# A change to a kernel

A Trainium2 kernel in raw Bass for eight cores. Each change is traced through the code before it is run; then its result is given, and at the end why.

## The inputs

From the reference program:

~~~python
D_MODEL = 1024
BATCH = 1
SEQ = 1024
DEPTH = 2
DEC_BATCH = 8
DEC_SEQ = 4
PAST_LEN = 2048
PAGE_SIZE = 128
D_MIX = D_MODEL
D_A = D_MIX // 2
HEAD_A = 64
N_HEADS_A = D_A // HEAD_A
LORA_W = 64
LORA_A = 64
LORA_G = 128
D_A_PROJ = 3 * D_A + LORA_W + LORA_A + LORA_G
SPLITS_A = (D_A, 2 * D_A, 3 * D_A, 3 * D_A + LORA_W, 3 * D_A + LORA_W + LORA_A)
D_B = D_MIX - D_A
S5_GROUP = 16
N_GROUPS_B = D_B // S5_GROUP
S5_STATE = 64
D_IN_AB = D_A_PROJ + D_B
HEAD_C = 128
HALF_C = HEAD_C // 2
N_HEADS_C = D_MIX // HEAD_C
SCALE_C = HALF_C ** -0.5
Q_BLOCK = 128
D_FF = 4 * D_MODEL
RMS_EPS = 1e-6
GN_EPS = 64e-5
DECAY_SCALE = math.exp(-0.5)
LAMBDA_INIT = 0.8 - 0.6 * math.exp(-0.3 * 1)
NEG_INF = -1e30
F32 = jnp.float32
kernel_name = 'hybrid_rwkv7_s5_diffattn_decoder_step'
~~~

The reference program's inputs, by name, type and shape, before any split over the cores:

~~~text
x_prompt: float32 [1, 1024, 1024]
x_sample: float32 [8, 4, 1024]
state_shift: float32 [8, 1792]
state_wkv: float32 [8, 8, 64, 64]
state_ssm_re: float32 [8, 32, 64]
state_ssm_im: float32 [8, 32, 64]
cache_k: float32 [160, 128, 8, 128]
cache_v: float32 [160, 128, 8, 128]
page_table: int32 [8, 16]
c_prompt: float32 [1, 1024]
c_sample: float32 [8, 1024]
norm_mix: float32 [2, 1024]
norm_mlp: float32 [2, 1024]
norm_f: float32 [1024]
w_ada: float32 [2, 1024, 6144]
b_ada: float32 [2, 6144]
w_out: float32 [2, 1024, 1024]
w_up: float32 [2, 1024, 4096]
w_down: float32 [2, 4096, 1024]
w_in_ab: float32 [1024, 2304]
rwkv_mu: float32 [1792]
rwkv_w0: float32 [512]
rwkv_w_up: float32 [64, 512]
rwkv_a0: float32 [512]
rwkv_a_up: float32 [64, 512]
rwkv_g_up: float32 [128, 512]
rwkv_k_k: float32 [512]
rwkv_k_a: float32 [512]
rwkv_r_k: float32 [8, 64]
rwkv_lnx_w: float32 [512]
rwkv_lnx_b: float32 [512]
s5_lam_re: float32 [32, 64]
s5_lam_im: float32 [32, 64]
s5_log_dt: float32 [32]
s5_b_re: float32 [32, 64, 16]
s5_b_im: float32 [32, 64, 16]
s5_c_re: float32 [32, 16, 64]
s5_c_im: float32 [32, 16, 64]
s5_d: float32 [32, 16]
s5_w_glu: float32 [512, 512]
s5_b_glu: float32 [512]
diff_w_qkv: float32 [1024, 3072]
diff_lq1: float32 [64]
diff_lk1: float32 [64]
diff_lq2: float32 [64]
diff_lk2: float32 [64]
diff_subln: float32 [128]
~~~

## The kernel

This version passes the check below. Parts that the changes do not touch are left out, as marked.

~~~python
import math
from contextlib import ExitStack
import numpy as np
import concourse.bass as bass
from concourse import mybir
F32 = mybir.dt.float32
I32 = mybir.dt.int32
F32R = mybir.dt.float32r
ALU = mybir.AluOpType
ACT = mybir.ActivationFunctionType
AX = mybir.AxisListType
P = 128
D = 1024
KT = D // P
CORES = 8
TP, NB, TS = 1024, 1, 4
NS = NB * TS
T = TP + NS
ND = NB + 1
# ... lines 20 to 29 left out
N_G, G_CH = 32, 16
# ... lines 31 to 34 left out
UW = P + 2 * NB
# ... lines 36 to 46 left out
for _name, _rows in (("norm_mix", 16), ("norm_mlp", 16), ("norm_f", 8), ("rwkv_mu", 14), ("rwkv_w0", 4),
                     ("rwkv_a0", 4), ("rwkv_k_k", 4), ("rwkv_k_a", 4), ("rwkv_r_k", 4), ("rwkv_lnx_w", 4),
                     ("rwkv_lnx_b", 4), ("s5_b_glu", 4), ("diff_subln", 1)):
    VEC[_name] = (sum(n for _, n in VEC.values()), _rows)
N_VEC = sum(n for _, n in VEC.values())
SH_M, SC_M, G_M, SH_F, SC_F, G_F = range(0, 48, 8)
N_ADA, ADA_FIRST = 48, 8
ADA_PAIR, ADA_S5_FIRST, ADA_S5_LAST = 6, 5, 3
ADA_S5 = range(N_ADA - ADA_S5_FIRST - ADA_S5_LAST, N_ADA)
AT_IN = ADA_FIRST
AT_U0 = AT_IN + 1 + 2 * N_PAIR + ADA_S5[0] - ADA_FIRST
AT_U = (AT_U0, AT_U0 + 3)
AT_ADA_S5 = [AT_U0 + 1, AT_U0 + 2] + [AT_U0 + 4 + i for i in range(len(ADA_S5) - 2)]
# ... lines 60 to 68 left out
def ada_batch(j):
    first = ADA_FIRST + j * ADA_PAIR
    return range(first, first + ADA_PAIR if j < N_PAIR - 1 else ADA_S5[0])
# ... lines 72 to 80 left out
def at_ada(n):
    if n in ADA_S5:
        return AT_ADA_S5[n - ADA_S5[0]]
    return n if n < ADA_FIRST else AT["ada", n]
# ... lines 85 to 95 left out
    before = [i for i in range(n) if slot_of(i) == slot_of(n)]
    last = before[-1] if before else None
    if n >= SPLIT_END and last < AT_OUT[0]:
        last = SPLIT_END - 1
    return last
def weight_stream(w):
# ... lines 102 to 118 left out
    u, late = dense(w_in, 0, 1792, 2), [ada[n] for n in ADA_S5]
# ... lines 120 to 125 left out
KIND = {step: kind for kind, steps in {
    "start": "step masks gain keep consts cond_sig silu vecs_turned cond_turned condT lam_dots lam_exps xin_turned xin_copied "
             "mod_sums mod_copied mod_turned mod_biased",
# ... lines 129 to 142 left out
    "s5": "scanned paired perm_made shift_turned shout_ready u_done u_copied s5_turned crow_turned crow_copied ut_turned ut_copied toeplitz by_used etx_turned rotated tm_made us_turned us_saved ut_zero "
          "etx_copied ety_turned ety_copied left h_states y_done gelu_done y_turned y_copied s5_states_turned "
          "sfin_rows d_rows dt_exp angles s5_funcs powers input_powers glu_sig glu_used",
# ... lines 146 to 151 left out
class Ledger:
# ... lines 153 to 159 left out
    def sig(self, engine, *steps, by=1):
        name = f"{engine}_{KIND.get(steps[0][0], steps[0][0])}"
# ... lines 162 to 165 left out
    def when(self, *step):
        if self.known is None:
            return self.sem("first_build"), 1
        name, value = self.known[step]
        return self.sem(name), value
    def own(self, engine, step):
        name = f"{engine}_{KIND.get(step[0], step[0])}"
# ... lines 173 to 190 left out
    return ap[:, TP:T].rearrange("p (b q) -> p b q", q=TS)
S5_ROWS = ("LOGDT", "LI", "DT", "AR", "AI", "MAG8", "FR", "FI", "C1", "S1", "A4R", "A4I", "P8C", "P8S", "LR", "DC",
           "TH", "W1", "W2", "W3", "W4")
U64, UI64, U16, NUI64, L16, L32, L64 = range(7)
U4, UI4, U4B, NUI4, L4 = range(5)
U_HALF = L8 + 1
U_UNITS = 2 * U_HALF
# ... lines 198 to 204 stand in the diff
N_HALF, HALF_SLOTS, PREP_LEAD, N_PREP = N_PAIR * TP // HW, 4 * TILE_LAG, 12, 10
POST = dict(zip((7, 8, 9, 10, 11, 19, 20, 21, 22, 23),
                ("mean", "center", "square", "var", "spread", "log", "exp", "norm", "gate", "out")))
POST_LAST = dict(enumerate(POST.values(), 7))
S_TM, S_D2, S_D4, S_D8, S_F, S_L1, S_L2, S_M1, S_M2, S_XY, S_ZQ, S_C0, S_C1 = range(N_STAGE)
N16 = N_PAIR * TS
SAMPLE_FIRST, SAMPLE_STEPS = (N_PAIR - 1) * TILE_LAG * N_TILE + 8, 26
# ... lines 212 to 230 left out
        first, last = (period * j if j else -PREP_LEAD), period * (j + 1) - 2 * ADA_PAIR - 1
# ... lines 232 to 246 left out
    bank, before, last, u = {}, {}, {6: None, 7: None}, 0
# ... lines 248 to 257 left out
def unit_free(unit):
    if unit is None:
        return ("mod_biased", ADA_FIRST - 1)
    return ("mod_biased", unit[1]) if unit[0] == "ada" else ("z_copied" if unit[0] == "z" else "lwa_made", unit[1], unit[2])
# ... lines 262 to 269 left out
class Memory:
    def __init__(self, nc, ctx):
# ... lines 272 to 292 left out
        self.ident, self.mean1, self.bd1 = (sb(n, [P, P]) for n in ("ident", "mean1", "bd1"))
# ... lines 294 to 302 left out
        self.shiftT = sb("shiftT", [P, ZT, NB])
# ... lines 304 to 308 left out
        self.core = sb("core_sb", [P, 1 + CORES])
# ... lines 310 to 314 left out
        self.banks = ctx.enter_context(nc.psum_tensor("banks", [P, 8, 512], F32))
# ... lines 316 to 319 left out
        self.srows = h[0:NB, 2048:2048 + ZT * P]
# ... lines 321 to 335 left out
        self.S, self.S1 = r.take(C64), r.take(C64)
# ... lines 337 to 344 left out
        self.Am, self.RN, self.SQo, self.RV = (r.take(HW) for _ in range(4))
# ... lines 346 to 355 left out
        self.few_lc, self.few_e2, self.few_sq, self.few_rk, self.few_rn, self.few_kn, self.few_bon, self.few_qo, self.few_rv = (
            r.take(N16) for _ in range(9))
# ... lines 358 to 363 left out
        self.few_kr, self.few_ka, self.few_kb = (r.take(2, N16) for _ in range(3))
# ... lines 365 to 376 left out
        self.few_s, self.few_s1, self.few_tt = (r.take(N_PAIR, C64) for _ in range(3))
# ... lines 378 to 380 left out
        self.U = r.take(N_G, L8, G_CH)
        r = Region(work, WORK)
        self.UsA = r.take(N_G, TS, G_CH, parts=NB)
        self.Us4 = r.take(N_G * G_CH, parts=NS)
        self.PWR, self.PWI = r.take(N_G, L8), r.take(N_G, L8)
        self.RPR, self.RPI = r.take(N_G, L8 - 1), r.take(N_G, L8 - 1)
        self.EC, self.ES = r.take(N_G, 17), r.take(N_G, 17)
        self.FC, self.FS = r.take(N_G, 8), r.take(N_G, 8)
# ... lines 389 to 391 left out
        self.BX, self.BY, self.CX, self.CY = (r.take(N_G, G_CH) for _ in range(4))
        r.at = BIG
        self.s5rows = r.take(3, P)
        self.c = {name: r.take(N_G) for name in S5_ROWS}
        assert lora_at <= BIG and BIG + 3 * P + N_G <= lora_at + T
        self.h0 = r.take(2, NB, N_G)
        self.h4, self.hfin = r.take(NB, N_G), r.take(N_G)
        self.rows2 = r.take(4, P)
        self.Hs = r.take(8, NC8 + 1)
        self.us = r.take(2, N_G)
# ... lines 402 to 413 left out
        self.UT = [r.take(8, UW), work[:, 8 * P:8 * P + 8 * UW].rearrange("p (g c) -> p g c", g=8)]
        self.q1, self.carry = r.take(8, G_CH), r.take(8, P)
        self.ETx, self.Tm = r.take(8, P), r.take(8, P)
        self.Yq = work[:, 0:8 * P].rearrange("p (j c) -> p j c", j=8)
        self.Yqs = r.take(4, P, parts=NB)
        r = Region(self.mbuf[:, 4 * T:8 * T], 4 * T)
        self.ETy, self.G1, self.q3 = (r.take(8, P) for _ in range(3))
# ... lines 421 to 452 left out
        self.g_m, self.g_f, self.gn, self.sf = (r.take(KT, TO) for _ in range(4))
# ... lines 454 to 483 left out
        led = Ledger(nc, ctx, known)
# ... lines 485 to 492 left out
def sync_program(nc, block, led, m, a, o):
    sig, when = led.sig, led.when
    @block.sync
    def _(sp):
        stream = weight_stream(a)
        def weights(first, last):
            for n in range(first, last):
# ... lines 500 to 505 left out
                for src, c0, cols in stream[n]:
                    kt = src.shape[0] // P
                    dst = m.slot(n)[:, at:at + kt * cols].rearrange("p (k c) -> p k c", k=kt)
                    sp.dma_start(dst, src[:, c0:c0 + cols].rearrange("(k p) c -> p k c", p=P)) \
                      .then_inc(*sig(f"slot{slot_of(n)}", ("weights_in", n), by=16))
# ... lines 511 to 525 left out
def gpsimd_program(nc, block, led, m, a, o):
    sig, when = led.sig, led.when
    @block.gpsimd
    def _(pool):
# ... lines 530 to 538 left out
        do(nc.gpsimd.memset(m.ident[:, :], 0.0))
        sel(m.ident[:, :], ALU.not_equal, 0, [[-1, P]], 1, fill=1.0)
# ... lines 541 to 574 left out
        dma(m.c["LOGDT"], a["s5_log_dt"].rearrange("(o g) -> o g", o=1).to_broadcast([P, N_G]), ("s5_rows_in",))
# ... lines 576 to 602 left out
        for v, (x, y) in enumerate((("re", "im"), ("im", "re"))):
            k = 8 + v
            pool.wait_ge(*when("crow_turned", k - 4))
            for h, src in enumerate((x, y)):
                pool.dma_start(m.rows2[0:N_G, k % 4, 64 * h:64 * h + 64], a[f"state_ssm_{src}"][0]) \
# ... lines 608 to 611 left out
        for i, who in enumerate(("s", "p")):
            pool.wait_ge(*when("sfin_rows", i))
            for h, n in enumerate(("re", "im")):
                dma(o[f"{who}_ssm_{n}"][0], m.s5rows[0:N_G, i, 64 * h:64 * h + 64], ("s5_out",))
# ... lines 616 to 655 left out
def tensor_program(nc, block, led, m):
    sig, when = led.sig, led.when
    banks = m.banks
    @block.tensor
    def _(pe):
        def mm(out, lhsT, rhs, start=True, stop=True):
            return nc.tensor.matmul(out, lhsT, rhs, start=start, stop=stop)
        def tr(out, in_):
            k = in_.shape[0]
            return nc.tensor.transpose(out, in_, m.ident[0:k, 0:k])
# ... lines 666 to 719 left out
        def dense_tiles(n0, items, src, ready=None):
            for n in range(n0, n0 + items):
                pe.wait_ge(*when("weights_in", n))
# ... lines 723 to 728 left out
        tr(banks[:, 0, 0:N_VEC], m.vrows[0:N_VEC, :])
        tr(banks[:, 0, 128:224], m.brows)
        for k in range(ZT):
            last = tr(banks[:, 2, k * NB:k * NB + NB], m.srows[:, k * P:k * P + P])
        last.then_inc(*sig("pe", ("vecs_turned",)))
        pe.wait_ge(*when("silu"))
        for k in range(KT):
            last = tr(banks[:, 1, k * ND:k * ND + ND], m.crows[:, k * P:k * P + P])
        last.then_inc(*sig("pe", ("cond_turned",)))
        for i, (t0, n) in enumerate(TILES):
            pe.wait_ge(*when("xin", i))
            for half in range(2):
                if i:
                    pe.wait_ge(*when("xin_copied", i - 1, half))
                for q in range(4):
                    k = half * 4 + q
                    last = tr(banks[:, 6 + half, q * P:q * P + n], m.yrow[0:n, i % 8, k * P:k * P + P])
                last.then_inc(*sig("pe", ("xin_turned", i, half)))
        def strip_sums(n, bank):
            for k in range(KT):
                s = slice(32 * (k % 4), 32 * (k % 4) + 32)
                ins = mm(banks[s, bank, 0:256], m.condT[:, k, :], m.wblock(at_ada(n))[:, k, :], k < 4, k >= 4)
            ins.then_inc(*sig("pe", ("mod_sums", n), ("weights_used", at_ada(n))))
        def strip_turn(n, bank):
            pe.wait_ge(*when("mod_copied", n))
            for h in range(2):
                last = mm(banks[:, bank, 256 + h * 16:256 + h * 16 + ND], m.modrow[:, h * P:h * P + P], m.pick[:, :])
            last.then_inc(*sig("pe", ("mod_turned", n)))
        def modulation(first, last):
            for n in range(first, last + 1):
                if n == first and n:
                    pe.wait_ge(*when("mod_biased", n - 1))
                elif n >= first + 2:
                    pe.wait_ge(*when("mod_biased" if n >= first + 3 else "mod_copied", n - 3 if n >= first + 3 else n - 2))
                if n < last:
                    pe.wait_ge(*when("weights_in", at_ada(n)))
                    strip_sums(n, 6 + n % 2)
                if n > first:
                    strip_turn(n - 1, 6 + n % 2)
# ... lines 768 to 781 left out
        def fill(steps):
            for kind, x, n, k in steps:
                unit = fill_unit(kind, x, n)
                bank = BANK[unit]
                if kind == "turn":
                    strip_turn(x, bank)
                elif kind == "ada":
                    pe.wait_ge(*when("weights_in", at_ada(x)))
                    pe.wait_ge(*when(*unit_free(BEFORE[unit])))
                    strip_sums(x, bank)
# ... lines 792 to 795 left out
                else:
                    zi, (t0, t1) = n // 3, CHUNKS[n % 3]
                    item = AT["v" if zi == 2 else "rk", x]
                    if k == 0:
                        pe.wait_ge(*when("weights_in", item))
# ... lines 801 to 805 left out
        def ada(batch):
            for n in batch:
                pe.wait_ge(*when("weights_in", at_ada(n)))
                pe.wait_ge(*when("mod_biased", n - 2 if n > batch[0] else n - 1))
                strip_sums(n, 6 + n % 2)
                if n > batch[0]:
                    strip_turn(n - 1, 6 + (n - 1) % 2)
            strip_turn(batch[-1], 6 + batch[-1] % 2)
# ... lines 814 to 818 left out
        def z_tile(n):
            item, at = ((AT_IN, n * P), (AT["rk", 0], (n - 2) * 1024), (AT["v", 0], 0))[(n >= 2) + (n == 4)]
            w = m.wblock(item)[:, :, at:at + P] if n < 2 else m.wblock(item, P, at)
            if n in (0, 2, 4):
                pe.wait_ge(*when("weights_in", item))
# ... lines 824 to 831 left out
        def u_unit(i):
            half, q = U_ORDER[i]
            n = AT_U[half]
            if i % U_HALF == 0:
                pe.wait_ge(*when("weights_in", n))
# ... lines 837 to 845 left out
        for s, old, new, prep, post, step in slots():
            for tile in (old, new):
                if tile:
                    tensor_rwkv_stage(pe, led, m, mm, tr, *tile)
            tensor_rwkv_around(pe, led, m, mm, prep, post)
            if step is not None:
                tensor_few(pe, led, m, mm, tr, step)
# ... lines 853 to 856 left out
        pe.wait_ge(*when("mod_biased", ada_batch(N_PAIR - 1)[-1]))
        for r in range(3):
            last = tr(banks[:, 6, r * 32:r * 32 + 32], m.s5rows[0:32, r, :])
        last.then_inc(*sig("pe", ("s5_turned",)))
        pe.wait_ge(*when("few_out_copied"))
        for j in range(N_PAIR):
            last = tr(banks[0:C64, 7, j * P:j * P + P], m.SF[:, j, :])
        last.then_inc(*sig("pe", ("states_turned",)))
        for i in range(len(U_IN_POST), U_UNITS):
            u_unit(i)
            if i == U_SHIFT:
# ... lines 868 to 870 left out
                for k in range(ZT):
                    last = tr(banks[0:ND, 4 + k // 4, (k % 4) * P:(k % 4) * P + P], m.lastz[:, k, :])
                last.then_inc(*sig("pe", ("shift_turned",)))
            if U_CROW <= i < U_CROW + 10:
                k = i - U_CROW
                pe.wait_ge(*when("crow_in", k))
                pe.wait_ge(*(when("crow_copied", k - 2) if k >= 2 else when("shout_ready")))
                n_rows = P if k < 8 else N_G
                tr(banks[:, 4 + k % 2, 0:n_rows], m.rows2[0:n_rows, k % 4, :]).then_inc(*sig("pe", ("crow_turned", k)))
            if i - 1 in U_ADA:
                n = ADA_S5[U_ADA.index(i - 1)]
                strip_turn(n, 6 + n % 2)
            if i in U_ADA:
                n = ADA_S5[U_ADA.index(i)]
                pe.wait_ge(*when("weights_in", at_ada(n)))
                pe.wait_ge(*(when("mod_biased", n - 2) if n - 2 in ADA_S5 else when("shout_ready")))
# ... lines 887 to 899 stand in the diff
        for part in range(3):
            pe.wait_ge(*when("y_copied", 3, part))
        pe.wait_ge(*when("weights_in", AT_GLU))
        for ft in range(4):
# ... lines 904 to 915 stand in the diff
        def up(g):
            hid = [x[:, 2 * (g % 2):2 * (g % 2) + 2, :] for x in (m.mhi, m.mlo)]
            split_item(up_item(g), 2, KT, m.hhi, m.hlo, norm_steps(0, 1) if g == 0 else None)
            return hid
        def down(g):
            i = 2 * (g % 2)
# ... lines 922 to 951 left out
        def own_items(n0, items, src, ready):
            for n in range(n0, n0 + items):
                i = n_own[0]
                n_own[0] += 1
                pe.wait_ge(*when("weights_in", n))
# ... lines 957 to 974 left out
        for h in range(KT):
            tr(banks[:, 4 + h // 4, (h % 4) * P:(h % 4) * P + P], m.kown[:, h, 0:OWN])
        for h in range(KT):
            last = tr(banks[0:NS, 6 + h // 4, (h % 4) * P:(h % 4) * P + P], m.kown[:, h, OWN:TO])
# ... lines 979 to 981 left out
        for s in range(H_C + 2):
# ... lines 983 to 991 left out
            for c in range(2):
# ... lines 993 to 995 left out
                if c == 0:
# ... lines 997 to 999 left out
                    for kb in range(8):
                        last = tr(banks[:, 4 + kb // 4, (kb % 4) * P:(kb % 4) * P + P],
# ... lines 1002 to 1010 left out
        tensor_sample_attention(pe, led, m, mm, tr)
# ... lines 1012 to 1023 left out
        for h in range(KT):
            tr(banks[:, h // 4, (h % 4) * P:(h % 4) * P + P], m.ho[:, h, 0:OWN])
        for h in range(KT):
            last = tr(banks[0:NS, 2 + h // 4, (h % 4) * P:(h % 4) * P + P], m.ho[:, h, OWN:TO])
        last.then_inc(*sig("pe", ("y_turned_rows",)))
def tensor_rwkv_stage(pe, led, m, mm, tr, g, stage):
    sig, when = led.sig, led.when
    j, _, cols = place(g)
    banks, p = m.banks, g % 2
# ... lines 1033 to 1036 left out
    us = (2 * p, 2 * p + 1)
    HALF = (slice(0, C64), slice(C64, P))
    units = [(h, ch) for h in range(2) for ch in range(2)]
    def cell(bank, ch, i, n=1):
# ... lines 1041 to 1053 left out
    elif stage == S_D2:
# ... lines 1055 to 1061 left out
        for i, src in enumerate((KA[:, 0, own], KA[:, 1, own], m.Z[:, j % 2, 2, cols], KR0[:, own])):
            last = tr(banks[:, a, i * P:i * P + P], src)
        last.then_inc(*sig("pe", ("tm_turned", g)))
    elif stage == S_D4:
# ... lines 1066 to 1068 left out
        for h, u in enumerate(us):
# ... lines 1070 to 1076 left out
    elif stage == S_D8:
        pe.wait_ge(*when("d4_copied", g))
        pe.wait_ge(*when("d4_copied_t", g))
        for h, u in enumerate(us):
# ... lines 1081 to 1085 left out
    elif stage == S_F:
# ... lines 1087 to 1089 left out
        for h, u in enumerate(us):
# ... lines 1091 to 1095 left out
    elif stage in (S_L1, S_M1):
# ... lines 1097 to 1100 left out
        for h, u in enumerate(us):
# ... lines 1102 to 1106 left out
    elif stage in (S_L2, S_M2):
# ... lines 1108 to 1110 left out
        for h, u in enumerate(us):
# ... lines 1112 to 1114 left out
    elif stage == S_XY:
        pe.wait_ge(*when("f_level", g, 2))
        pe.wait_ge(*when("rhs_ready", g))
        for h, u in enumerate(us):
# ... lines 1119 to 1141 left out
        bank, k = (a, b)[ch], g % N_TILE
# ... lines 1143 to 1153 left out
def tensor_rwkv_around(pe, led, m, mm, prep, post):
    sig, when = led.sig, led.when
# ... lines 1156 to 1158 left out
    if post:
        h, name = post
        j, _, cols = half_place(h)
# ... lines 1162 to 1182 left out
def tensor_few(pe, led, m, mm, tr, step):
    sig, when = led.sig, led.when
    bank = m.banks[:, 7, :]
# ... lines 1186 to 1189 left out
    if step == 1:
# ... lines 1191 to 1195 left out
        for j in range(N_PAIR):
            last = tr(bank[:, 64 + j * C64:64 + j * C64 + C64], m.SOUT[:, 1, j * P:j * P + P])
        last.then_inc(*sig("pe", ("few_sums",)))
    elif step == 5:
        pe.wait_ge(*when("few_ready"))
        for i, src in enumerate((m.few_kb[:, 0, :], m.few_kb[:, 1, :], None, m.few_kr[:, 0, :])):
            last = tr(rows[:, i * P:i * P + P], m.few_v if src is None else src)
# ... lines 1203 to 1250 left out
        pe.wait_ge(*when("few_square"))
        mm(bank[:, 0:N16], m.bd1[:, :], m.few_sq)
        for j in range(N_PAIR):
            last = mm(bank[:, N16 + j * TS:N16 + j * TS + TS], m.lorw[:, 1, j * P:j * P + P], m.sgd[:, TP:T])
        last.then_inc(*sig("pe", ("few_var",)))
    elif step == 24:
        pe.wait_ge(*when("few_mixed"))
# ... lines 1258 to 1264 stand in the diff
        return [(gg, 8 * q + gg, (gg % 2) * 256) for gg in range(8)]
    def turn_inputs(q):
        pe.wait_ge(*(when("rotated", q - 1) if q else when("u_copied", U_UNITS - 1)))
        for gg, g, c0 in groups(q):
# ... lines 1269 to 1275 stand in the diff
                turn_inputs(q)
            for odd in range(2):
                for pair in range(4):
                    j, rows = 2 * pair + odd, slice(32 * pair, 32 * pair + 32)
                    last = mm(banks[rows, 4 + gg // 4, (gg % 4) * P:(gg % 4) * P + P],
                              m.BBp[:, gg, 1 - odd:3 - odd, :].rearrange("p j n -> p (j n)"),
                              m.CAp[:, gg, 7 - j:15 - j, :].rearrange("p j n -> p (j n)"), not odd, bool(odd))
        last.then_inc(*sig("pe", ("toeplitz", q)))
# ... lines 1284 to 1289 stand in the diff
    def turn_y(q):
        pe.wait_ge(*when("etx_copied", q))
        if q == 0:
            pe.wait_ge(*when("perm_made"))
        for gg in range(8):
            last = mm(banks[:, 6 + gg // 4, (gg % 4) * P:(gg % 4) * P + P],
# ... lines 1296 to 1301 stand in the diff
                last = mm(banks[:, 6 + half, (gg % 4) * P:(gg % 4) * P + P], m.perm, m.G1[:, gg, :])
            last.then_inc(*sig("pe", ("paired", q, half)))
    def left(q):
        pe.wait_ge(*when("ety_copied", q))
        pe.wait_ge(*when("ut_copied", q))
        pe.wait_ge(*when("tm_made", q))
        if q:
            pe.wait_ge(*when("y_copied", q - 1, 2))
        for gg, g, c0 in groups(q):
# ... lines 1311 to 1328 stand in the diff
        for part in range(3):
            for jj in range(4):
                c0 = jj * P
                if part < 2:
                    last = tr(banks[:, part, c0:c0 + P], m.Yq[:, 4 * part + jj, :])
                else:
# ... lines 1335 to 1351 stand in the diff
        if q < 3:
            turn_y(q + 1)
def tensor_sample_attention(pe, led, m, mm, tr):
    sig, when = led.sig, led.when
    banks = m.banks
    pe.wait_ge(*when("o_copied", H_C - 1))
    pe.wait_ge(*when("o_copied", H_C - 2))
    def turn_page(b, p):
# ... lines 1360 to 1362 left out
        for half in range(2):
            if e:
                pe.wait_ge(*when("page_copied", e - 1, half))
            for q in range(4):
                h = half * 4 + q
                last = tr(banks[:, 4 + half, q * P:q * P + P], m.page(n)[:, h * P:h * P + P])
            last.then_inc(*sig("pe", ("page_turned", e, half), *([("page_used", n)] if half else [])))
    def turn_outputs(b):
        pe.wait_ge(*when("os_copied", b))
        for i in range(2):
            last = tr(banks[:, 7, i * P:i * P + P], m.Os[:, i, :])
# ... lines 1374 to 1376 left out
    for b in range(NB):
# ... lines 1378 to 1422 left out
    turn_outputs(NB - 1)
def vector_program(nc, block, led, m):
    sig, when = led.sig, led.when
    banks, v = m.banks, nc.vector
    vec = m.vec
    @block.vector
    def _(ve):
# ... lines 1430 to 1439 left out
        def cp(out, x, *steps):
            do(v.tensor_copy(out, x), *steps)
# ... lines 1442 to 1449 left out
        ident = m.ident
# ... lines 1451 to 1455 left out
        cp(m.eye[0:C64, :], m.ident[0:C64, 0:C64])
        cp(m.eye[C64:P, :], m.ident[C64:P, C64:P])
# ... lines 1458 to 1463 left out
        cp(m.shiftT[:, :, :], banks[:, 2, 0:ZT * NB].rearrange("p (k b) -> p k b", b=NB))
        ve.wait_ge(*when("cond_turned"))
        do(v.memset(m.condT[:, :, :], 0.0))
        do(v.tensor_reduce(m.pick[:, :], ident[:, :].rearrange("p (s b) -> p b s", s=4)[:, 0:ND, :], AX.X, ALU.add))
# ... lines 1468 to 1491 left out
        ve.wait_ge(*when("mod_biased", ADA_FIRST - 1))
# ... lines 1493 to 1577 left out
        ve.wait_ge(*when("mod_biased", ADA_S5[ADA_S5_FIRST - 1]))
# ... lines 1579 to 1584 left out
        for ft in range(4):
            n, s = next_set()
            ve.wait_ge(*when("glu_sig", ft))
            tt(m.mT[:, 4 + ft, :], m.yT[:, ft, :], m.sT, ALU.mult, ("glu_used", ft), *([("mixed", 0)] if ft == 3 else []))
            split_y(4 + ft)
# ... lines 1590 to 1611 left out
        def hidden_square(g, t):
            n, _ = next_set()
# ... lines 1614 to 1645 left out
        for _ in range(8):
# ... lines 1647 to 1689 left out
        ve.wait_ge(*when("mod_biased", N_ADA - 1))
# ... lines 1691 to 1734 left out
def vector_rwkv_stage(led, m, V_, g, stage):
    ve, do, tt, ts, stt, cp = (V_[x] for x in ("ve", "do", "tt", "ts", "stt", "cp"))
    when, banks, p = led.when, m.banks, g % 2
    j, k, _ = place(g)
    a, b, c = 4, 2 * p, 2 * p + 1
    KR1, QO, h = m.Z[:, j % 2, 0, place(g)[2]], m.mT[:, j, place(g)[2]], g // 4
    us = slice(2 * p, 2 * p + 2)
    F, PW = m.FF[:, us, :], m.PW
    def cells(bank, first=0):
# ... lines 1744 to 1748 left out
    elif stage == S_D2:
        ve.wait_ge(*when("d2", g))
        cp(PW[:, 0, us, :], cells(b), ("d2_copied", g))
    elif stage == S_D4:
        ve.wait_ge(*when("d4", g))
        tt(F, F, cells(b, 2), ALU.add)
        cp(PW[:, 0, us, :], cells(b), ("d4_copied", g))
# ... lines 1756 to 1761 left out
    elif stage in (S_L1, S_M1):
        lv = int(stage == S_M1)
        ve.wait_ge(*when("level_p1", g, lv))
        cp(PW[:, 0, us, :], cells(b), ("level_copied", g, lv))
# ... lines 1766 to 1774 left out
    elif stage in (S_C0, S_C1):
        ch = stage - S_C0
        q, bank = 2 * k + ch, (a, b)[ch]
        Q, _, D = (m.QTD[:, 2 * p + ch, i, :] for i in range(3))
# ... lines 1779 to 1791 left out
    ve, do, tt, ts, stt, cp = (V_[x] for x in ("ve", "do", "tt", "ts", "stt", "cp"))
    when, around, M = led.when, m.banks[:, 5, :], ALU.mult
# ... lines 1794 to 1826 left out
def vector_rwkv_post(led, m, V_, h, name):
    ve, tt, ts, stt = (V_[x] for x in ("ve", "tt", "ts", "stt"))
    when, around = led.when, m.banks[:, 5, :]
    j, _, cols = half_place(h)
# ... lines 1831 to 1844 left out
def vector_few(led, m, V_, step):
    ve, do, tt, ts, stt, cp = (V_[x] for x in ("ve", "do", "tt", "ts", "stt", "cp"))
    when, M, A = led.when, ALU.mult, ALU.add
    bank, rows = m.banks[:, 7, :], m.banks[0:N16, 7, :]
# ... lines 1849 to 1892 left out
    elif step == 8:
# ... lines 1894 to 1898 left out
        stt(m.few_ff, m.fewG[:, :, 2, :], -1.0, mid(m.ident[0:N16, 0:N16], 2), M, A, ("few_masked",))
# ... lines 1900 to 1935 left out
def vector_s5(nc, led, m, V_):
    when = led.when
    ve, do, tt, ts, stt, cp = (V_[x] for x in ("ve", "do", "tt", "ts", "stt", "cp"))
    banks, v = m.banks, nc.vector
    A, S, M = ALU.add, ALU.subtract, ALU.mult
# ... lines 1941 to 1986 left out
    tmp8 = m.q3.rearrange("p g c -> p (g c)")[:, 0:N_G * 8].rearrange("p (g i) -> p g i", g=N_G)
# ... lines 1988 to 2006 left out
    for _ in range(3):
# ... lines 2008 to 2013 left out
    for R, I in ((m.EC, m.ES), (m.FC, m.FS)):
# ... lines 2015 to 2026 left out
    do(v.memset(m.Hs[:, :, 0:1], 0.0))
# ... lines 2028 to 2031 left out
    def input_powers(q):
        gs = slice(8 * q, 8 * q + 8)
        bx, by = over(m.BX[:, gs, :], L8 - 1), over(m.BY[:, gs, :], L8 - 1)
        pr, pi = rep(m.RPR[:, gs, :], G_CH), rep(m.RPI[:, gs, :], G_CH)
        t, lo = wide(m.q3)[:, :, 0:L8 - 1, :], slice(0, L8 - 1)
        tt(m.ABx[:, :, lo, :], bx, pr, M)
        tt(t, by, pi, M)
        tt(m.ABx[:, :, lo, :], m.ABx[:, :, lo, :], t, S)
        cp(m.ABx[:, :, 7, :], m.BX[:, gs, :], ("input_powers", q))
# ... lines 2041 to 2060 left out
    ve.wait_ge(*when("crow_copied", 1))
    output_powers(0)
    input_powers(0)
# ... lines 2064 to 2066 left out
    ve.wait_ge(*when("us_saved"))
    for UT in m.UT:
        do(v.memset(UT[64:128, :, P:P + NB], 0.0))
        do(v.memset(UT[0:64, :, P + NB:UW], 0.0), *([("ut_zero",)] if UT is m.UT[1] else []))
    for q in range(4):
        gs = slice(8 * q, 8 * q + 8)
        COS, SIN = m.turns[q]
        ve.wait_ge(*when("toeplitz", q))
        if q:
            ve.wait_ge(*when("y_done", q - 1))
        for gg in range(8):
            g = 8 * q + gg
            stt(m.Tm[:, gg, :], m.ident[:, :], DC[:, g:g + 1], banks[:, 4 + gg // 4, (gg % 4) * P:(gg % 4) * P + P], M, A,
                *([("tm_made", q)] if gg == 7 else []))
# ... lines 2081 to 2086 stand in the diff
        tt(m.G1, bx[:, :, 0:P], COS, M)
        tt(m.G1, m.G1, m.q3, A)
        t, u = m.q1[:, :, 0:NB], m.q1[:, :, NB:2 * NB]
        tt(t, m.h0[:, 0, :, gs].rearrange("p b g -> p g b"), rep(A4R[:, gs], NB), M)
        tt(t, t, bx[:, :, P + NB:UW], A, ("rotated", q))
        tt(u, m.h0[:, 1, :, gs].rearrange("p b g -> p g b"), rep(A4I[:, gs], NB), M)
        tt(m.h4[:, :, gs].rearrange("p b g -> p g b"), t, u, S)
        for gg in range(8):
            g = 8 * q + gg
            mag = MAG8[:, g:g + 1].to_broadcast([P, NC8])
            do(v.tensor_tensor_scan(m.G1[:, gg, :], mag, m.G1[:, gg, :], 0.0, M, A), *([("scanned", q, gg // 4)] if gg % 4 == 3 else []))
        tt(m.Hs[:, :, 1:129], m.G1, COS, M)
        for half in range(2):
            ve.wait_ge(*when("paired", q, half))
        partner = banks[:, 6:8, :].rearrange("p b (g c) -> p (b g) c", g=4)
# ... lines 2102 to 2111 stand in the diff
    ve, do, tt, ts, stt, cp, red = (V_[x] for x in ("ve", "do", "tt", "ts", "stt", "cp", "red"))
    banks, v, ident = m.banks, nc.vector, m.ident
    ve.wait_ge(*when("o_done", H_C - 1))
    ve.wait_ge(*when("qs_saved"))
    by_row = ident[:, :].rearrange("p (g u c q) -> p u g q c", u=4, c=2, q=4)
    for half in range(2):
        red(m.csel[:, 16 * half:16 * half + 16].rearrange("p (g q) -> p g q", q=4), by_row[:, half, :, :, :], ALU.add)
    c1 = ident[:, :].rearrange("p (a c q) -> p a c q", c=2, q=4)[:, :, 1, :]
# ... lines 2120 to 2124 left out
    red(m.sel4, ident[:, :].rearrange("p (a q) -> p q a", q=4), ALU.add)
# ... lines 2126 to 2139 left out
    def outputs(b):
        ve.wait_ge(*when("os_turned", b))
        src = banks[:, 7, 0:256].rearrange("p (h s) -> p h s", s=32)
        cp(m.oo[:, :, OWN:TO], src[:, :, 0:4], ("os_done", b), *([("oT_done",)] if b == NB - 1 else []))
    qpad(0)
    for b in range(NB):
# ... lines 2146 to 2151 left out
        for p in range(N_PAGES):
# ... lines 2153 to 2159 left out
            if b and p == 2:
                outputs(b - 1)
# ... lines 2162 to 2173 left out
        if b + 2 < NB:
# ... lines 2175 to 2177 left out
    outputs(NB - 1)
def scalar_program(nc, block, led, m, a):
    sig, when = led.sig, led.when
    banks, vec = m.banks, m.vec
    @block.scalar
    def _(ac):
# ... lines 2184 to 2190 left out
        def cp(out, x, *steps):
            do(nc.scalar.copy(out, x), *steps)
# ... lines 2193 to 2222 left out
        def bias_rows(n, bank):
            layer, s = n // 24, (n % 24) * 2
            for h in range(2):
                act(m.modT[:, layer, s + h, :], banks[:, bank, 256 + h * 16:256 + h * 16 + ND], ACT.Identity,
                    *([("mod_biased", n)] if h else []), bias=m.bT[:, layer * 48 + s + h:layer * 48 + s + h + 1])
# ... lines 2228 to 2281 left out
        def fill(steps):
            for kind, x, n, k in steps:
# ... lines 2284 to 2293 left out
                elif kind == "ada":
                    mod_row(x, x == ADA_FIRST, BANK["ada", x])
                elif kind == "turn":
                    mod_bias(x, BANK["ada", x])
        def mod_row(n, first, bank):
            ac.wait_ge(*when("mod_sums", n))
            if not first:
                ac.wait_ge(*when("mod_turned", n - 1))
            cp(m.modrow, banks[:, bank, 0:256], ("mod_copied", n))
        def mod_bias(n, bank):
            ac.wait_ge(*when("mod_turned", n))
            bias_rows(n, bank)
        def ada(batch):
            for n in list(batch) + [batch[-1] + 1]:
                if n in batch:
                    mod_row(n, n == batch[0], 6 + n % 2)
                if n > batch[0]:
                    mod_bias(n - 1, 6 + (n - 1) % 2)
# ... lines 2312 to 2369 left out
        def crow(k):
# ... lines 2371 to 2375 left out
            else:
                dst, sign = m.h0[:, k % 2, 0, :], (1.0, -1.0)[k % 2]
                src = src[:, 0:N_G]
            cp(dst[0:64], src[0:64])
            act(dst[64:128], src[64:128], ACT.Copy, ("crow_copied", k), scale=sign)
        for i in range(len(U_COPY_IN_POST), U_UNITS):
# ... lines 2382 to 2388 left out
            if i == U_SHIFT:
                shift_rows()
            if U_CROW <= i < U_CROW + 10:
                crow(i - U_CROW)
            if i - 1 in U_ADA:
                n = ADA_S5[U_ADA.index(i - 1)]
                mod_bias(n, 6 + n % 2)
            if i in U_ADA:
                n = ADA_S5[U_ADA.index(i)]
# ... lines 2398 to 2405 stand in the diff
                ac.wait_ge(*when("y_done", q - 2))
            UT, gs = m.UT[q % 2], slice(8 * q, 8 * q + 8)
            for i in range(4):
                cp(UT[:, 2 * i:2 * i + 2, 0:P], banks[:, i, :].rearrange("p (g c) -> p g c", g=2)[:, :, 0:P])
            if q == 0:
                ac.wait_ge(*when("ut_zero"))
            cp(UT[0:64, :, P], m.us[0:64, 0, gs])
            cp(UT[64:128, :, P + NB], m.us[64:128, 1, gs], ("ut_copied", q))
        def turned_matrix(q, step, dst, copied):
            ac.wait_ge(*when(step, q))
            for half in range(2):
# ... lines 2417 to 2427 stand in the diff
                g0 = 64 * i
                src = banks[:, i, :].rearrange("p (g j n) -> p g j n", g=4, n=G_CH)
                dst = m.Yq[:, :, g0:g0 + 64].rearrange("p j (g n) -> p g j n", n=G_CH)
                act(dst, src, ACT.Gelu_apprx_tanh)
                src = banks[0:NB, 2 + i, :].rearrange("p (g j n) -> p g j n", g=4, n=G_CH)[:, :, 0:4, :]
                dst = m.Yqs[:, :, g0:g0 + 64].rearrange("p j (g n) -> p g j n", n=G_CH)
                act(dst, src, ACT.Gelu_apprx_tanh, *([("gelu_done", q)] if i else []))
            if q < 3:
                turned_matrix(q + 1, *matrix_x)
            ac.wait_ge(*when("y_turned", q))
            for part in range(3):
# ... lines 2439 to 2441 left out
                else:
                    dst, src = smp(m.yT[:, q, :]).rearrange("p b j -> p j b"), src[:, :, 0:NB]
                cp(dst, src, ("y_copied", q, part))
            if q < 3:
                turned_matrix(q + 1, *matrix_y)
        ac.wait_ge(*when("s5_states_turned"))
        cp(m.s5rows[0:N_G, 0, :], banks[0:N_G, 6, 0:P], ("sfin_rows", 0))
        cp(m.s5rows[0:N_G, 1, :], banks[0:N_G, 6, P:2 * P], ("sfin_rows", 1))
        def split_y(k):
            cp(m.hhi[:, k, :], m.mT[:, k, :], ("y_hi", k))
        def split_weights(n):
            if n >= SPLIT_END:
                return
            ac.wait_ge(*when("weights_in", n))
# ... lines 2456 to 2464 left out
        split_weights(AT_OUT[0])
        for ft in range(4):
            n, s = next_set()
            ac.wait_ge(*when("set_done", n))
            if ft:
                ac.wait_ge(*when("glu_used", ft - 1))
# ... lines 2471 to 2480 stand in the diff
        def split_norm(layer, w):
            for k in range(KT):
                ac.wait_ge(*when("h_scaled", layer, w, k))
                u, G, sh = m.sq[:, k % 2, :], m.gain[:, layer, w, k, :], m.modT[:, layer, (SH_M, SH_F)[w] + k, :]
                for i, cols in enumerate((slice(0, TP), slice(TP, T))):
                    act(u[:, cols], u[:, cols], ACT.Identity, bias=sh[:, i:i + 1], scale=G[:, i:i + 1])
                cp(m.hhi[:, k, :], u, ("h_hi", layer, w, k))
        ac.wait_ge(*when("s5_out"))
        for _ in range(8):
# ... lines 2490 to 2504 left out
        def down(g):
            for _ in range(KT):
# ... lines 2507 to 2586 left out
def scalar_rwkv_stage(ac, led, m, act, cp, g, stage):
    when, banks, p = led.when, m.banks, g % 2
    a, b, c = 4, 2 * p, 2 * p + 1
    us = slice(2 * p, 2 * p + 2)
    def cells(bank):
        return banks[:, bank, 0:P].rearrange("p (u t) -> p u t", t=C64)
    if stage == S_D2:
        ac.wait_ge(*when("d2", g))
        cp(m.PW[:, 1, us, :], cells(c), ("d2_copied_t", g))
        ac.wait_ge(*when("tm_turned", g))
        cp(m.TM[:, p, :, :], banks[:, a, :].rearrange("p (i f) -> p i f", i=4), ("tm_ready", g))
    elif stage == S_D4:
        ac.wait_ge(*when("d4", g))
        cp(m.PW[:, 1, us, :], cells(c), ("d4_copied_t", g))
    elif stage == S_D8:
        ac.wait_ge(*when("d8", g))
        cp(m.PW[:, 0, us, :], cells(c), ("d8_copied", g))
# ... lines 2604 to 2607 left out
    elif stage in (S_L1, S_M1):
        lv = int(stage == S_M1)
        ac.wait_ge(*when("level_p1", g, lv))
        cp(m.FT[:, us, :], cells(a), ("level_copied_t", g, lv))
# ... lines 2612 to 2620 left out
    when = led.when
# ... lines 2622 to 2637 left out
def scalar_rwkv_post(ac, led, m, act, h, name):
    when = led.when
    j, _, cols = half_place(h)
# ... lines 2641 to 2649 left out
    when, bank = led.when, m.banks[:, 7, :]
# ... lines 2651 to 2663 left out
def scalar_sample_attention(nc, ac, led, m, act, cp):
    when = led.when
    banks = m.banks
    for b in range(NB):
# ... lines 2668 to 2680 left out
_OUTS = [("y_prompt", (1, OWN, D)), ("y_sample", (NB, TS, D)), ("p_shift", (1, 1792)), ("p_wkv", (1, 8, 64, 64)),
         ("p_ssm_re", (1, 32, 64)), ("p_ssm_im", (1, 32, 64)), ("p_k", (1, OWN, H_C, P)), ("p_v", (1, OWN, H_C, P)),
         ("s_shift", (NB, 1792)), ("s_wkv", (NB, 8, 64, 64)), ("s_ssm_re", (NB, 32, 64)), ("s_ssm_im", (NB, 32, 64)),
         ("s_k", (NB, TS, H_C, P)), ("s_v", (NB, TS, H_C, P))]
_BY_ROWS = ("y_prompt", "p_k", "p_v")
_BY_SAMPLE = ("x_sample", "state_shift", "state_wkv", "state_ssm_re", "state_ssm_im", "page_table", "c_sample")
def kernel(**inputs):
# ... lines 2688 to 2700 left out
    _, known = build(None)
    nc, _ = build(known)
# ... lines 2703 to 2709 left out
    return tuple(joined(n) for n, _ in _OUTS)
~~~

## The check

Each version is built for the chip and then run in the instruction-level simulator with its race detector on. The run must end, and the outputs must be finite and agree with the reference within bounds. A version can fail by a data race, a semaphore race, a deadlock, NaN or inf, wrong values, a read of memory that it has not written, or a refusal by the build. The simulator fills memory that was never written with NaN and refuses most reads of bytes that still belong to an earlier tile.

## Change 1, to the kernel above

~~~diff
--- before.py
+++ after.py
@@ -198,7 +198,7 @@
 U_ORDER = [(half, q) for half in range(2) for q in (L8, *range(L8))]
 U_IN_POST = {"mean": 0, "var": 1, "gate": 2}
 U_COPY_IN_POST = {"var": 0, "exp": 1}
-U_SHIFT, U_CROW, U_ADA, U_US = 4, 6, (5, 7, 12, 14, 16), 15
+U_SHIFT, U_CROW, U_ADA, U_US = 4, 6, (5, 7, 11, 13, 15), 16
 N_TILE, N_STAGE, TILE_LAG = TP // P, 13, 7
 N_ALL = N_PAIR * N_TILE
 HW = 4 * P
@@ -887,13 +887,13 @@
                 strip_sums(n, 6 + n % 2)
             if i == U_US:
                 pe.wait_ge(*when("us_in"))
-                pe.wait_ge(*when("crow_copied", 9))
+                pe.wait_ge(*when("mod_biased", ADA_S5[ADA_S5_FIRST - 2]))
                 for g in range(N_G):
                     us = m.UsA[:, g, :, :].rearrange("p j n -> p (j n)")
-                    mm(banks[0:64, 4, g:g + 1], us, m.ident[0:NB, 0:NB])
-                    last = mm(banks[64:128, 4, N_G + g:N_G + g + 1], us, m.ident[0:NB, 0:NB])
+                    mm(banks[0:64, 7, g:g + 1], us, m.ident[0:NB, 0:NB])
+                    last = mm(banks[64:128, 7, N_G + g:N_G + g + 1], us, m.ident[0:NB, 0:NB])
                 last.then_inc(*sig("pe", ("us_turned",)))
-        tensor_s5(pe, led, m, mm, tr)
+        tensor_s5(pe, led, m, mm, tr, strip_sums, strip_turn)
         pe.wait_ge(*when("s5_states"))
         tr(banks[0:N_G, 6, 0:P], m.h4[:, 0, :])
         tr(banks[0:N_G, 6, P:2 * P], m.hfin).then_inc(*sig("pe", ("s5_states_turned",)))
@@ -904,12 +904,6 @@
             w = m.slot(AT_GLU).rearrange("p (k c) -> p k c", k=4)
             ptile(lambda k: w[:, k, ft * P:ft * P + P], lambda k: m.yT[:, k, :], kts=4,
                   used=AT_GLU if ft == 3 else None)
-            if ft:
-                n = ADA_S5[ADA_S5_FIRST + ft - 1]
-                pe.wait_ge(*when("weights_in", at_ada(n)))
-                pe.wait_ge(*(when("mod_biased", n - 1) if ft > 1 else when("sfin_rows", 1)))
-                strip_sums(n, 7)
-                strip_turn(n, 7)
         for n in range(4):
             split_item(AT_OUT[0] + n, 2, KT, m.hhi, m.hlo, [("y_split", k) for k in range(KT)] if n == 0 else None)
         norm_sums((0, 1))
@@ -1258,7 +1252,7 @@
         for j in range(N_PAIR):
             last = tr(bank[0:C64, j * P:j * P + P], m.few_s1[:, j, :])
         last.then_inc(*sig("pe", ("few_out",)))
-def tensor_s5(pe, led, m, mm, tr):
+def tensor_s5(pe, led, m, mm, tr, strip_sums, strip_turn):
     sig, when = led.sig, led.when
     banks = m.banks
     def groups(q):
@@ -1269,7 +1263,7 @@
             last = tr(banks[:, gg // 2, c0:c0 + P], m.U[:, g, :, :].rearrange("p j n -> p (j n)"))
         last.then_inc(*sig("pe", ("ut_turned", q)))
     def toeplitz(q):
-        pe.wait_ge(*(when("by_used", q - 1) if q else when("us_saved")))
+        pe.wait_ge(*(when("by_used", q - 1) if q else when("crow_copied", 9)))
         pe.wait_ge(*when("powers", q))
         for gg, g, _ in groups(q):
             if q and gg == 4:
@@ -1284,6 +1278,8 @@
     def turn_x(q):
         pe.wait_ge(*when("input_powers", q))
         pe.wait_ge(*(when("h_states", q - 1) if q else when("mod_biased", ADA_S5[ADA_S5_FIRST - 1])))
+        if q == 0:
+            pe.wait_ge(*when("us_saved"))
         for gg in range(8):
             last = tr(banks[:, 6 + gg // 4, (gg % 4) * P:(gg % 4) * P + P], m.ABx[:, gg, :, :].rearrange("p j n -> p (j n)"))
         last.then_inc(*sig("pe", ("etx_turned", q)))
@@ -1296,6 +1292,8 @@
                       m.ABx[:, gg, :, :].rearrange("p j n -> p (j n)"), m.perm)
         last.then_inc(*sig("pe", ("ety_turned", q)))
     def pair_up(q):
+        if q < 3:
+            pe.wait_ge(*when("mod_biased", ADA_S5[ADA_S5_FIRST + q]))
         for half in range(2):
             pe.wait_ge(*when("scanned", q, half))
             for gg in range(4 * half, 4 * half + 4):
@@ -1311,18 +1309,21 @@
             mm(banks[:, gg // 2, c0:c0 + UW], m.ETx[:, gg, :], m.UT[q % 2][:, gg, :])
             last = mm(banks[:, 4 + gg // 2, c0:c0 + UW], m.ETy[:, gg, :], m.UT[q % 2][:, gg, :])
         last.then_inc(*sig("pe", ("left", q)))
-    def outputs(q):
-        pe.wait_ge(*when("h_states", q))
+    def out_at(gg):
+        return banks[:, gg // 4, (gg % 4) * P:(gg % 4) * P + P]
+    def outputs_of_inputs(q):
         if q < 3:
             pe.wait_ge(*when("ut_copied", q + 1))
         for gg, g, _ in groups(q):
-            UT = m.UT[q % 2][:, gg, :]
-            out = banks[:, gg // 4, (gg % 4) * P:(gg % 4) * P + P]
-            outs = banks[0:NB, 2 + gg // 4, (gg % 4) * P:(gg % 4) * P + P]
-            mm(out, UT[:, 0:P], m.Tm[:, gg, :], True, False)
-            mm(out, m.Hs[:, gg, 0:P], m.carry[:, gg, :], False, True)
-            mm(outs, UT[:, P:P + NB], m.Tm[:, gg, :], True, False)
-            last = mm(outs, m.h0[:, 0, :, g], m.carry[:, gg, :], False, True)
+            mm(out_at(gg), m.UT[q % 2][:, gg, 0:P], m.Tm[:, gg, :], True, False)
+        for gg, g, _ in groups(q):
+            outs = banks[0:NB, 2 + gg // 4, (gg % 4) * P:(gg % 4) * P + 64]
+            mm(outs, m.UT[q % 2][:, gg, P:P + NB], m.Tm[:, gg, 0:64], True, False)
+            mm(outs, m.h0[:, 0, :, g], m.carry[:, gg, 0:64], False, True)
+    def outputs_of_states(q):
+        pe.wait_ge(*when("h_states", q))
+        for gg, g, _ in groups(q):
+            last = mm(out_at(gg), m.Hs[:, gg, 0:P], m.carry[:, gg, :], False, True)
         last.then_inc(*sig("pe", ("y_done", q)))
     def turn_outputs(q):
         pe.wait_ge(*when("gelu_done", q))
@@ -1335,17 +1336,22 @@
                     last = tr(banks[:, 2, c0:c0 + NB], m.Yqs[:, jj, :])
         last.then_inc(*sig("pe", ("y_turned", q)))
     toeplitz(0)
+    turn_x(0)
     turn_inputs(0)
-    turn_x(0)
     turn_y(0)
     for q in range(4):
         left(q)
         if q < 3:
+            n = ADA_S5[ADA_S5_FIRST + q]
+            pe.wait_ge(*when("weights_in", at_ada(n)))
+            strip_sums(n, 7)
+            strip_turn(n, 7)
             toeplitz(q + 1)
         else:
-            pe.wait_ge(*when("by_used", q))
+            pe.wait_ge(*when("rotated", q))
         pair_up(q)
-        outputs(q)
+        outputs_of_inputs(q)
+        outputs_of_states(q)
         if q < 3:
             turn_x(q + 1)
         turn_outputs(q)
@@ -2081,6 +2087,8 @@
         cp(m.carry, m.CAp[:, :, 8:16, :].rearrange("p g j n -> p g (j n)"))
         if q < 3:
             output_powers(q + 1)
+            ve.wait_ge(*when("ety_turned", q))
+            input_powers(q + 1)
         ve.wait_ge(*when("left", q))
         bx, by = (banks[:, b:b + 4, :].rearrange("p b (g c) -> p (b g) c", g=2) for b in (0, 4))
         tt(m.q3, by[:, :, 0:P], SIN, M, ("by_used", q))
@@ -2102,10 +2110,7 @@
         tt(m.q3, partner, SIN, M)
         tt(m.Hs[:, :, 1:129], m.Hs[:, :, 1:129], m.q3, S)
         cp(m.hfin[:, gs], m.Hs[:, :, 128], ("h_states", q), *([("s5_states",)] if q == 3 else []))
-        if q < 3:
-            ve.wait_ge(*when("ety_turned", q))
-            input_powers(q + 1)
-        if q == 0:
+        if q == 1:
             rotations(3)
 def vector_sample_attention(nc, led, m, V_):
     when = led.when
@@ -2398,8 +2403,8 @@
                 mod_row(n, False, 6 + n % 2)
             if i == U_US:
                 ac.wait_ge(*when("us_turned"))
-                cp(m.us[0:64, 0, :], banks[0:64, 4, 0:N_G])
-                cp(m.us[64:128, 1, :], banks[64:128, 4, N_G:2 * N_G], ("us_saved",))
+                cp(m.us[0:64, 0, :], banks[0:64, 7, 0:N_G])
+                cp(m.us[64:128, 1, :], banks[64:128, 7, N_G:2 * N_G], ("us_saved",))
         def turned_inputs(q):
             ac.wait_ge(*when("ut_turned", q))
             if q >= 2:
@@ -2417,11 +2422,14 @@
                 cp(dst[:, 4 * half:4 * half + 4, :], banks[:, 6 + half, :].rearrange("p (g c) -> p g c", g=4),
                    *([(copied, q)] if half else []))
         matrix_x, matrix_y = ("etx_turned", m.ETx, "etx_copied"), ("ety_turned", m.ETy, "ety_copied")
+        turned_matrix(0, *matrix_x)
         turned_inputs(0)
-        turned_matrix(0, *matrix_x)
         turned_matrix(0, *matrix_y)
         for q in range(4):
             if q < 3:
+                n = ADA_S5[ADA_S5_FIRST + q]
+                mod_row(n, False, 7)
+                mod_bias(n, 7)
                 turned_inputs(q + 1)
             ac.wait_ge(*when("y_done", q))
             for i in range(2):
@@ -2471,10 +2479,6 @@
             for c, (t0, t1) in enumerate(CHUNKS):
                 act(m.sT[:, t0:t1], banks[:, s + c, 0:t1 - t0], ACT.Sigmoid, *([("glu_sig", ft), ("set_free", n)] if c == 2 else []),
                     bias=vec("s5_b_glu", ft))
-            if ft:
-                n = ADA_S5[ADA_S5_FIRST + ft - 1]
-                mod_row(n, False, 7)
-                mod_bias(n, 7)
             ac.wait_ge(*when("glu_used", ft))
             split_y(4 + ft)
         split_weights(AT_OUT[0] + 1)
~~~

### Trace

1. Hunks in order.
 - `U_ADA` becomes (5, 7, 11, 13, 15) and `U_US` becomes 16: the places of strips 40..44 and of the us turn.
 - The us turn moves from bank 4 to bank 7, and its wait from `crow_copied 9` to `mod_biased ADA_S5[3]`.
 - The strips in the GLU loop go (tensor and scalar); `tensor_s5` receives `strip_sums` and `strip_turn`.
 - `toeplitz(0)` waits `crow_copied 9`; `turn_x(0)` gains `us_saved`.
 - `pair_up` gains `mod_biased ADA_S5[5 + q]`.
 - `outputs` splits into `outputs_of_inputs` and `outputs_of_states`; the sample outputs narrow to 64 columns.
 - `turn_x(0)` goes ahead of `turn_inputs(0)`; strips 45..47 in bank 7 follow `left(q)`; the q = 3 wait becomes `rotated`.
 - Vector: `input_powers(q+1)` moves ahead of the wait on `left`; `rotations(3)` moves to q = 1.
 - Scalar: us is read from bank 7, ETx is copied before UT, and strip copies enter the q loop.

2. Strips and us. `N_ADA` = 48, so `ADA_S5` = 40..47. The `U_ADA` places take n = 40, 41, 42, 43, 44 in banks 6, 7, 6, 7, 6. With `L8` = 8, `U_UNITS` = 18, and i = 15 and 16 both exist. At i = 16 tensor issues `strip_turn(44)` in bank 6, then waits `mod_biased` 43, the last reader of bank 7 among the strips, then writes us to bank 7. Scalar at i = 16 does `mod_bias(44)`, then waits `us_turned`; the orders agree. Is bank 7 reused before us is read? `turn_x(0)` is the next writer, and it has `pe.wait_ge(*when("us_saved"))`. This closes.

3. `toeplitz(0)` writes banks 4 and 5. Their last earlier users among the printed lines are the crow turns, k = 0..9 at i = 6..15, and `crow_copied 9` is the last copy. The us turn no longer uses bank 4. This closes.

4. `turn_x(0)` writes banks 6 and 7. Bank 6 was last read by `mod_bias(44)`, covered by `mod_biased ADA_S5[4]`; bank 7 by the us copy. Scalar now copies ETx first, after `etx_turned 0`, and then UT; tensor issues `turn_x(0)`, `turn_inputs(0)`, `turn_y(0)`, and `turn_y(0)` waits `etx_copied`. No cycle. The start of the region holding ETx is in lines left out, so its overlap with older data cannot be checked.

5. Vector reorder. At q = 0, after the carry copy and `output_powers(1)`, vector waits `ety_turned 0` and runs `input_powers(1)`, which overwrites ABx. ABx is read by `turn_x(0)` and `turn_y(0)`, both issued ahead of `ety_turned 0`, and matmuls complete in program order by the Trainium skill's TensorE page. The temporary `m.q3` belongs to vector, and its next use, `tt(m.q3, by...)`, comes after. `left(q)` needs `tm_made`, issued before this wait, so there is no cycle. `rotations(3)` at the end of q = 1 still precedes q = 3; its body is left out.

6. Strip after `left(q)`. The tensor lines at q = 0 are:
 `left(q)`, then `pe.wait_ge(*when("weights_in", at_ada(n)))`, `strip_sums(n, 7)`, `strip_turn(n, 7)`, `toeplitz(q + 1)`.
 Which banks does `left` fill? `groups` gives c0 = (gg % 2) * 256, and the second matmul writes `banks[:, 4 + gg // 2, c0:c0 + UW]`. For gg = 6, that is bank 7, columns 0..129; for gg = 7, bank 7, columns 256..385 (UW = 130). `strip_sums(45, 7)` writes `banks[s, 7, 0:256]` on all four quadrants, over the whole result of group 6. `strip_turn` writes columns 256..257 and 272..273, over part of group 7.

7. Who reads bank 7 between them? Vector: `ve.wait_ge(*when("left", q))`, then `by` = banks 4..7 and `tt(m.q3, by[:, :, 0:P], SIN, M, ("by_used", q))`. This reads bank 7 columns 0..127 and 256..383. The event that frees the bank is `by_used` q. Does tensor wait for it before `strip_sums`? The only wait between `left` and `strip_sums` is `weights_in`. The wait `by_used` sits in `toeplitz(q + 1)`, after both strip calls. The added `pair_up` wait on `mod_biased` protects the strip from `pair_up`, not `by` from the strip.

8. Can another chain order it? `strip_sums` contains no wait. `strip_turn` waits `mod_copied` 45, which scalar issues after `mod_sums` 45; scalar's `mod_row(n, False, 7)` waits only `mod_sums` and `mod_turned 44`. Neither follows vector's read. `weights_in` 45 comes from the sync queue, and that loop's waits are left out in part; the printed body is a DMA into the slot, and nothing printed ties it to `by_used` of the current q. The weight is three places after strip 42's in the stream and can be loaded well before. So TensorE's write and VectorE's read of the same bytes of bank 7 are unordered, at q = 0, 1 and 2. The Trainium skill's PSUM page adds that a TensorE write against a VectorE read on one bank and quadrant is an error that the hardware does not arbitrate. The suspicion stands.

9. Split outputs. `outputs_of_inputs` runs `mm(out_at(gg), ..., True, False)` for gg = 0..7: gg = 0..3 in bank 0 at columns 0, 128, 256, 384, gg = 4..7 in bank 1, on all 128 partitions. The second halves, `mm(out_at(gg), ..., False, True)`, follow only in `outputs_of_states`. Do the starts disturb each other? The PSUM page of the Trainium skill states that a starting matmul clears the written-bits of the whole 2 KiB bank on its quadrants, and that a later non-starting matmul overwrites where the bit is clear. The start of gg = 3 clears the bits of gg = 0, 1, 2. Their carry matmuls therefore overwrite, and the UT·Tm term is lost in six of the eight groups. The former `outputs` ran each pair back to back, so no group was left open across a start. The sample pairs still run back to back. This is a second fault, giving finite wrong values.

10. Remaining places. Sample width: gelu reads `[:, :, 0:4, :]` with n = 16, that is 64 columns of each 128, all written. Banks 0..3 are overwritten by `outputs_of_inputs` after `scanned`, which follows the `bx` reads on vector; `pair_up` at q = 3 waits `rotated`, which follows both the `by` and the `bx` reads. At q < 3 `toeplitz(q + 1)` has waited `by_used` before `pair_up` writes banks 6 and 7. The removed GLU strips: 45..47 are now biased within the s5 loop, before the later `mod_biased N_ADA - 1` wait. Scalar's copies come ahead of `turned_inputs(q + 1)`, which tensor's `strip_turn` needs first, so no cycle shows.

11. Weighing. Two faults stand. The missing order on bank 7 is met at q = 0 directly after `left(0)`, before any output is formed, and the race detector needs only the absent ordering. The lost accumulation is certain too but begins later, in the output stage of q = 0, and shows only when values are compared. The forecast is a data race in bank 7 between `strip_sums(45, 7)` and the vector read of `by`.

Verdict before the run: it fails with a data race (chance of passing: 3 in 100).

### Result

The version failed with a data race.

~~~text
PsumBankConflict: PSUM bank conflict (core 0): DVE READ(banks) and the earlier PE WRITE(banks) both use PSUM bank 7, partitions 0-31, and nothing orders them: the earlier instruction is PE instruction #4964 and engine DVE is only synchronized with PE instructions through #4954.
Prior Instruction I-6849 :  PE Matmult out=[dt.float32@banks_set+3856:[[4096, 128], [1, 2]]] in=[dt.float32@strip_pick_set:[[2, 128], [1, 2]], dt.float32@modulation_rows_set+128:[[256, 128], [1, 128]]] start_tensor_calc=True stop_tensor_calc=True tile_size=(128, 128) tile_position=(0, 0)  update:S[pe_start]++1
Current Instruction I-19014 : DVE TensorTensor wait:S[pe_s5]>=36 out=[dt.float32@mix_buffer_set+6160:[[8224, 128], [1, 1024]]] in=[dt.float32@banks_set+2048:[[4096, 128], [256, 8], [1, 128]], dt.float32@work_set+11308:[[16432, 128], [1, 1024]]] op=AluOpType.mult  update:S[vector_s5]++1
~~~

## Trying a fix

Steps 6 to 8 found this race. The earlier PE write at `banks_set+3856` is bank 7, column 272, the second `strip_turn` product. The DVE read starts at 2048, bank 4. PE #4964 is ten past #4954: eight sums, two turns. Step 9's cleared written-bits need mending too.

~~~diff
--- before.py
+++ after.py
@@ -1316,5 +1316,5 @@
             pe.wait_ge(*when("ut_copied", q + 1))
         for gg, g, _ in groups(q):
-            mm(out_at(gg), m.UT[q % 2][:, gg, 0:P], m.Tm[:, gg, :], True, False)
+            mm(out_at(gg), m.UT[q % 2][:, gg, 0:P], m.Tm[:, gg, :], gg % 4 == 0, False)
         for gg, g, _ in groups(q):
             outs = banks[0:NB, 2 + gg // 4, (gg % 4) * P:(gg % 4) * P + 64]
@@ -1345,4 +1345,5 @@
             n = ADA_S5[ADA_S5_FIRST + q]
             pe.wait_ge(*when("weights_in", at_ada(n)))
+            pe.wait_ge(*when("by_used", q))
             strip_sums(n, 7)
             strip_turn(n, 7)
~~~

The `by_used` wait puts each strip after vector's last read of bank 7, and vector reaches it without needing the strip. With one start per output bank, groups 1 to 3 find clear bits and overwrite, and all carry products then add. The risks are a refusal of a first product without a start, an overlap in left-out regions such as ETx or `rotations(3)`, and a wait in the left-out weight stream. A pass is the likelier outcome. Chance of passing: 77 in 100.

The patched version stopped with an error in the simulator.

~~~text
RuntimeError: I-6964: start=False matmul into banks outside an open accumulation group in that PSUM bank (none started, already stopped, or the data belongs to another group): missing start=True?
~~~

### A second try, on top of the first

The bank 7 race no longer shows, and the run stops earlier in the instruction numbering, at I-6964. The first patch fell short on the second fault. With its `gg % 4 == 0`, group 0 opened an accumulation group in bank 0, and `out_at(1)` then got a product with `start=False` on other columns. The message refuses exactly that: a matmul outside an open group, or on data of another group. Restoring a start for every group alone would bring back step 9's cleared bits, since `outputs_of_inputs` still leaves four groups of each bank open. The fault is the split of the prompt pairs. A repair can close each pair before the next start in its bank, so the `UT` product moves into `outputs_of_states`, next to its carry product. The sample pairs already close one by one and stay early.

~~~diff
--- before.py
+++ after.py
@@ -1316,6 +1316,4 @@
             pe.wait_ge(*when("ut_copied", q + 1))
         for gg, g, _ in groups(q):
-            mm(out_at(gg), m.UT[q % 2][:, gg, 0:P], m.Tm[:, gg, :], gg % 4 == 0, False)
-        for gg, g, _ in groups(q):
             outs = banks[0:NB, 2 + gg // 4, (gg % 4) * P:(gg % 4) * P + 64]
             mm(outs, m.UT[q % 2][:, gg, P:P + NB], m.Tm[:, gg, 0:64], True, False)
@@ -1324,4 +1322,5 @@
         pe.wait_ge(*when("h_states", q))
         for gg, g, _ in groups(q):
+            mm(out_at(gg), m.UT[q % 2][:, gg, 0:P], m.Tm[:, gg, :], True, False)
             last = mm(out_at(gg), m.Hs[:, gg, 0:P], m.carry[:, gg, :], False, True)
         last.then_inc(*sig("pe", ("y_done", q)))
~~~

Each prompt output is now opened and closed by two adjacent products, as in the kernel before the change, so no start meets an open group. `y_done` still follows the last product, and `UT` and `Tm` are rewritten only after it. The sample products need `carry`, which the `scanned` wait in `pair_up` covers. What remains is risk in left-out lines: region overlaps of ETx, `rotations(3)` and the stream order. A pass is likely. Chance of passing: 84 in 100.

The patched version passed the check.

The run confirms the last patch, which was not run on a chip. It cures both faults but gives up the early prompt products. No run tested the `by_used` wait alone.

The second try misreads the message. Counting each printed wait as one instruction, I-6964 is group 1's carry product; its first product would be near I-6939. So "The message refuses exactly that" is wrong, and so is "The fault is the split": the stop flags, not the split alone, led to the refusal. The first try's "last read of bank 7" is too wide: `by_used` marks vector's last read of `left`'s result there, and `partner` reads the bank later.

## Why change 1 failed

The rule for the race is the PSUM page's: accesses by different engines to one bank and quadrant need an order. In the starting kernel the strips stood in the GLU loop, the first behind `sfin_rows`.

The second fault has its own rule. A start clears the whole bank's written-bits on the quadrants it writes, so only the first product there may start when groups in it stay open together. The starting kernel closed each pair before the next start.

The first patch obeyed that rule, but here the simulator also refuses a product with `start=False` after the group in its bank and quadrants has stopped. Group 0's carry product still had `stop=True`, so group 1's carry product came outside the open group. Its first product, with `start=False` on other columns, had been accepted. `gg % 4 == 3` as the stop is the likely mend that keeps the split.

A chip can be harmed: that page says such a collision raises an error and corrupts reads, and `strip_sums` can also overwrite group 6 before it is read.

The trace in hindsight. The forecast was right. Steps 6 to 8 decided it, and they hold. Step 11 names `strip_sums(45, 7)`; the message prints the second `strip_turn` matmul of the same unordered run, so both writes are unordered. Step 9's second fault is real by the PSUM page: six of eight groups lose UT·Tm. The first run stopped before showing it, and no run had it alone; the patched version does not have it, since each pair closes before the next start. Step 11 says that it shows only when values are compared, and step 9 speaks of finite wrong values. That fits a chip, but in the check it is likely wrong (not run): the change also had `stop=True` on group 0's carry product, so the simulator would refuse group 1's carry product at the latest. Step 4 (the start of ETx's region), step 5 (the body of `rotations`) and step 8 (part of the sync loop's waits) rested on left-out lines; the message settles step 8's doubt.

To carry over. When work that borrows a PSUM bank is moved between a matmul stage and its reader on another engine, check that the reader's finish is ordered before the first borrowed write, by a wait or another chain, and not only before a later stage. When groups in disjoint columns of one bank and the same quadrants are left open together, check both flags: no start after the first product, and, for the simulator, no stop before the last. On trn2 the stop flag has no observable effect.
